# A change to a kernel

A Trainium2 kernel in Tile for eight cores. Each change is traced through the code before it is run; then its result is given, and at the end why.

## The inputs

From the reference program:

~~~python
D_MODEL = 1024
BATCH = 1
SEQ = 512
DEPTH = 4
N_MIXERS = 3
HEAD_DIM = 64
N_HEADS = D_MODEL // HEAD_DIM
Q_BLOCK = 128
NSA_KV_GROUPS = 4
NSA_CMP_LEN = 32
NSA_CMP_STRIDE = 16
NSA_CMP_HIDDEN = 256
NSA_SEL_LEN = 64
NSA_TOP_N = 16
NSA_WINDOW = 512
NSA_IN_DIM = N_HEADS * HEAD_DIM + 6 * NSA_KV_GROUPS * HEAD_DIM + 3 * N_HEADS
SB_IN_DIM = 3 * N_HEADS * HEAD_DIM
SWA_KV_HEADS = 2
SWA_WINDOW = 128
SWA_IN_DIM = (N_HEADS + 2 * SWA_KV_HEADS) * HEAD_DIM
D_FF = 2816
CONV_WIDTH = 3
RMS_EPS = 1e-6
NEG_INF = -1e30
SEL_FORCE = 1e4
N_NSA_LAYERS = (DEPTH + 2) // 3
N_SB_LAYERS = (DEPTH + 1) // 3
N_SWA_LAYERS = DEPTH // 3
kernel_name = "hybrid_nsa_stickbreak_swasink_convffn"
_drawn_inputs = setup_float32
def setup_float32(seed: int = 0) -> dict:
    key = jax.random.key(0)
    ks = jax.random.split(key, 20)
    f32 = jnp.float32
    hd = N_HEADS * HEAD_DIM
    def nrm(k, shape, fan_in):
        return jax.random.normal(k, shape, f32) * fan_in ** -0.5
    return {
        'x': jax.random.normal(ks[0], (BATCH, SEQ, D_MODEL), f32),
        'norm_g': 1.0 + 0.1 * jax.random.normal(ks[1], (DEPTH, 4, D_MODEL), f32),
        'nsa_w_in': nrm(ks[2], (N_NSA_LAYERS, D_MODEL, NSA_IN_DIM), D_MODEL),
        'nsa_cmp_pos': 0.1 * jax.random.normal(ks[3], (N_NSA_LAYERS, 2, NSA_CMP_LEN, HEAD_DIM), f32),
        'nsa_cmp_w1': nrm(ks[4], (N_NSA_LAYERS, 2, NSA_CMP_LEN * HEAD_DIM, NSA_CMP_HIDDEN), NSA_CMP_LEN * HEAD_DIM),
        'nsa_cmp_w2': nrm(ks[5], (N_NSA_LAYERS, 2, NSA_CMP_HIDDEN, HEAD_DIM), NSA_CMP_HIDDEN),
        'nsa_w_out': nrm(ks[6], (N_NSA_LAYERS, hd, D_MODEL), hd),
        'sb_w_in': nrm(ks[7], (N_SB_LAYERS, D_MODEL, SB_IN_DIM), D_MODEL),
        'sb_w_out': nrm(ks[8], (N_SB_LAYERS, hd, D_MODEL), hd),
        'swa_w_in': nrm(ks[9], (N_SWA_LAYERS, D_MODEL, SWA_IN_DIM), D_MODEL),
        'swa_sinks': 0.5 * jax.random.normal(ks[10], (N_SWA_LAYERS, N_HEADS), f32),
        'swa_w_out': nrm(ks[11], (N_SWA_LAYERS, hd, D_MODEL), hd),
        'ffn_w_up': nrm(ks[12], (DEPTH, D_MODEL, 2 * D_FF), D_MODEL),
        'ffn_conv_w': nrm(ks[13], (DEPTH, CONV_WIDTH, 2 * D_FF), CONV_WIDTH),
        'ffn_conv_b': 0.02 * jax.random.normal(ks[14], (DEPTH, 2 * D_FF), f32),
        'ffn_w_down': nrm(ks[15], (DEPTH, D_FF, D_MODEL), D_FF),
    }
def setup_float32(seed=0):
    import zlib
    import numpy as np
    out = dict(_drawn_inputs(seed))
    spreads = {}
    factors = {}
    for name, (base, spread) in spreads.items():
        noise = np.random.default_rng([zlib.crc32(name.encode()), seed]).standard_normal(out[name].shape)
        drawn = base * np.exp(spread * noise) if base else spread * noise
        out[name] = jnp.asarray(drawn.astype(out[name].dtype))
    for name, factor in factors.items():
        out[name] = (out[name] * factor).astype(out[name].dtype)
    return out
def setup_inputs():
    return {k: jnp.asarray(v).astype(jnp.bfloat16) for k, v in setup_float32(0).items()}
~~~

## The kernel

This version passes the check below. Parts that the changes do not touch are left out, as marked.

~~~python
import ml_dtypes
import numpy as np
import concourse.bass as bass
from concourse import mybir
BF = mybir.dt.bfloat16
F32 = mybir.dt.float32
ACTF = mybir.ActivationFunctionType
OP = mybir.AluOpType
AX = mybir.AxisListType
RG = [list(range(8))]
NEG = -1.0e30
D, S, H, DH, FF = 1024, 512, 16, 64, 2816
FC = FF // 8
EPS = 1e-6
JP = [128, 128, 96]
def input_shard_spec():
    return {"x": (None, ("core_a", "core_b", "hbm"), None)}
def _host_tables():
    p = np.arange(128)
    x = np.arange(512)
    ident = np.eye(128, dtype=np.float32)
    pair = (p[:, None] % 64 == p[None, :] % 64).astype(np.float32)
# ... lines 23 to 57 left out
def kernel(tc, ins, outs):
    nc = tc.nc
    out = outs[0]
    V, A, P, T, SP = nc.vector, nc.scalar, nc.gpsimd, nc.tensor, nc.sync
    from contextlib import ExitStack
    es = ExitStack()
    with es:
        const = es.enter_context(tc.sbuf_pool(name="const", bufs=1))
        wp = es.enter_context(tc.sbuf_pool(name="wp", bufs=1))
        st = es.enter_context(tc.sbuf_pool(name="st", bufs=1))
        land = es.enter_context(tc.sbuf_pool(name="land", bufs=1))
        psum = es.enter_context(tc.psum_pool(name="psum", bufs=8))
        def ps(shape=None, dt=F32):
            return psum.tile(shape or [128, 512], dt, name="ps", tag="ps")
        def tabset(n):
            tc.keep_in_program_order(A.preload_act_table_set(n))
        A.preload_act_table_set("natural_log_exp_and_others")
# ... lines 75 to 81 left out
        xb = const.tile([128, 512], BF, name="xb")
        for hf in range(2):
            SP.dma_start(out=xb[hf * 64:(hf + 1) * 64, :], in_=ins["x"][0, :, hf * 512:(hf + 1) * 512])
        pair = const.tile([128, 128], F32, name="pair")
        SP.dma_start(out=pair[:], in_=t_pair[:, :])
        def load_g(l, rows=(0, 4), g=None):
            if g is None:
                g = wp.tile([128, 4, 512], BF, name="g", tag="g", bufs=2)
            for hf in range(2):
                src = ins["norm_g"][l, rows[0]:rows[1], hf * 512:(hf + 1) * 512]
                SP.dma_start(out=g[hf * 64:(hf + 1) * 64, rows[0]:rows[1], :],
                             in_=src.unsqueeze(0).broadcast_to([64, rows[1] - rows[0], 512]))
            return g
        gts = {0: load_g(0, (0, 1))}
        bfc = const.tile([128, 1280], BF, name="bfc")
        SP.dma_start(out=bfc[:], in_=t_bfc[:, :])
        ident = bfc[:, 0:128]
# ... lines 99 to 104 left out
        nones = const.tile([128, 512], BF, name="nones")
        V.memset(nones[:], -1.0)
        def warm(n):
            if n:
                d = ps()
                for _ in range(n):
                    T.matmul(d[:], lhsT=nones[:, 0:128], rhs=nones[:], start=True, stop=True)
        def wslice(w, c0, n, nm, j=None):
            a = w[j, :, c0] if j is not None else w[:, c0]
            return a.rearrange("(k p) c -> p k c", p=128)
        def load_nsa_in(j, defer=False):
            w = wp.tile([128, 8, 518], BF, name="w_in", tag="w_in", bufs=1)
            W = ins["nsa_w_in"]
            kv = [1024 + t * 256 + (pid // 2) * 64 for t in range(6)]
            def ld(dst0, src0, n):
                SP.dma_start(out=w[:, :, dst0:dst0 + n],
                             in_=W[j, :, bass.ds(src0, n)].rearrange("(k p) c -> p k c", p=128))
# ... lines 122 to 126 left out
            def late():
                ld(384, kv[3], 64)
                ld(448, kv[5], 64)
                ld(512, 2560 + pid * 6, 6)
# ... lines 131 to 135 left out
        def load_nsa_cmp(j):
            w1 = wp.tile([128, 32, 256], BF, name="w1", tag="w1", bufs=1)
            for c in range(2):
                SP.dma_start(out=w1[c * 64:(c + 1) * 64, :, :],
                             in_=ins["nsa_cmp_w1"][j, c].rearrange("(l d) h -> d l h", d=64))
            w2 = wp.tile([128, 2, 2, 64], BF, name="w2", tag="w2", bufs=1)
            for c in range(2):
                SP.dma_start(out=w2[:, c, :, :], in_=ins["nsa_cmp_w2"][j, c].rearrange("(m p) d -> p m d", p=128))
            pos = wp.tile([32, 128], BF, name="pos", tag="pos", bufs=1)
            for c in range(2):
                SP.dma_start(out=pos[:, c * 64:(c + 1) * 64], in_=ins["nsa_cmp_pos"][j, c])
            return w1, w2, pos
        def load_sb_in():
            w = wp.tile([128, 8, 384], BF, name="w_in", tag="w_in", bufs=1)
            for t in range(3):
                SP.dma_start(out=w[:, :, t * 128:(t + 1) * 128],
                             in_=ins["sb_w_in"][0, :, bass.ds(t * 1024 + pid * 128, 128)].rearrange("(k p) c -> p k c", p=128))
            return w
        def load_swa_in():
            w = wp.tile([128, 8, 256], BF, name="w_in", tag="w_in", bufs=1)
            W = ins["swa_w_in"]
            kg = (pid // 4) * 64
            for d0, s0, n in [(0, pid * 128, 128), (128, 1024 + kg, 64), (192, 1152 + kg, 64)]:
                SP.dma_start(out=w[:, :, d0:d0 + n], in_=W[0, :, bass.ds(s0, n)].rearrange("(k p) c -> p k c", p=128))
            return w
        def load_wo(W, j):
            w = wp.tile([128, 8, 1024], BF, name="wo", tag="wo", bufs=1)
            SP.dma_start(out=w[:], in_=W[j].rearrange("(k p) c -> p k c", p=128))
            return w
        def load_up(l):
            w = wp.tile([128, 8, 2, FC], BF, name="wup", tag="wup", bufs=1)
            for gv in range(2):
                SP.dma_start(out=w[:, :, gv, :],
                             in_=ins["ffn_w_up"][l, :, bass.ds(gv * FF + pid * FC, FC)].rearrange("(k p) c -> p k c", p=128))
            return w
        def load_down(l, j):
            W = ins["ffn_w_down"][l].rearrange("(r q) c -> q r c", q=FC)
            w = wp.tile([128, 8, 1024], BF, name=f"wd{j}", tag=f"wd{j}", bufs=1)
            n = JP[j]
            SP.dma_start(out=w[0:n, :, :], in_=W[j * 128:j * 128 + n])
            return w
        WT = {}
        gates_n = [0]
        def gate(src, chain):
            gates_n[0] += 1
            t = const.tile([1, 8], BF, name=f"gate{gates_n[0]}")
            SP.dma_start(out=t[0:1, 0:2], in_=src)
            if chain:
                SP.dma_start(out=t[0:1, 4:6], in_=t[0:1, 0:2])
        mix_in = [lambda: load_nsa_in(0, True), load_sb_in, load_swa_in, lambda: load_nsa_in(1)]
        mix_out = [("nsa_w_out", 0), ("sb_w_out", 0), ("swa_w_out", 0), ("nsa_w_out", 1)]
        def fetch(what, l):
            if what == "in":
                WT["in", l] = mix_in[l]()
            elif what == "cmp":
                WT["cmp", l] = load_nsa_cmp(0 if l == 0 else 1)
            elif what == "wo":
                WT["wo", l] = load_wo(ins[mix_out[l][0]], mix_out[l][1])
            elif what == "up":
                WT["up", l] = load_up(l)
            elif what == "g":
                gts[l] = load_g(l)
            elif what == "g0":
                load_g(0, (1, 4), gts[0])
            elif what == "core":
                load_core()
            elif what == "cp":
                load_cp()
            else:
                WT[what, l] = load_down(l, what)
        plan = {
# ... lines 207 to 222 left out
        }
        def run_plan(seg, l, src):
            if plan[seg, l]:
                gate(src, seg in "XY")
                for what, ll in plan[seg, l]:
                    fetch(what, ll)
        fetch("in", 0)
        core = const.tile([128, 1600], F32, name="core")
        cbt = const.tile([128, 2, 4, 32], F32, name="cbt")
# ... lines 232 to 234 left out
        cp = const.tile([16, 2, FC], BF, name="cp")
        snk = const.tile([128, 2], BF, name="snk")
        sink = const.tile([128, 2], F32, name="sink")
        cpt = const.tile([128, 2, 3, 16], F32, name="cpt")
        def load_core():
            SP.dma_start(out=core[:], in_=t_core[bass.ds(pid, 1)].rearrange("o p f -> (o p) f"))
            SP.dma_start(out=cbt[:].rearrange("p a b c -> p (a b c)"), in_=t_cb[bass.ds(pid, 1)].rearrange("o p f -> (o p) f"))
        def load_cp():
            for gv in range(2):
                SP.dma_start(out=cp[0:12, gv, :], in_=ins["ffn_conv_w"][:, :, bass.ds(gv * FF + pid * FC, FC)].rearrange("l k c -> (l k) c"))
                SP.dma_start(out=cp[12:16, gv, :], in_=ins["ffn_conv_b"][:, bass.ds(gv * FF + pid * FC, FC)])
            SP.dma_start(out=snk[:], in_=ins["swa_sinks"][0:1, bass.ds(pid * 2, 2)].broadcast_to([128, 2]))
        def conv_params():
            V.tensor_copy(sink[:], snk[:])
            for gv in range(2):
                for j in range(3):
                    n = JP[j]
                    pt = ps([128, 16], BF)
                    T.transpose(pt[0:n, :], cp[:, gv, j * 128:j * 128 + n], ident[0:16, 0:16])
                    V.tensor_copy(cpt[0:n, gv, j, :], pt[0:n, :])
        ag = [land.tile([128, 8, 8, 64], BF, name=f"ag{k}") for k in range(2)]
        aa = [land.tile([128, 8, 64], BF, name=f"aa{k}") for k in range(2)]
        fa = [[land.tile([128, 8, 64], BF, name=f"fa{k}_{j}") for j in range(3)] for k in range(2)]
        fin = ag[0][:].rearrange("p r k f -> p r (k f)")
        shared = [b[:] for b in ag] + [b[:] for b in aa] + [t[:] for b in fa for t in b]
        cc = es.enter_context(tc.collective(replica_groups=RG, shared_outs=shared, sems=40))
        semi = [0]
        def exchange(dst, src, **kw):
            s = cc.sems[semi[0]]
            semi[0] += 1
            inc = cc.remote_dma_broadcast_einops(dst, src, remote_sem=s, **kw)
            cc.wait_inc(s, inc, acquire=[dst])
        h = st.tile([128, 512], F32, name="h", tag="h", bufs=2)
        P.tensor_copy(h[:], xb[:])
        def small(shape, nm, dt=F32):
            return st.tile(shape, dt, name=nm, tag=nm, bufs=2)
        def sumsq(src):
            junk = st.tile([128, 512], BF, name="sqj", tag="sqj", bufs=1)
            ss = small([128, 1], "ss")
            A.activation(junk[:], src, ACTF.Square, accum_out=ss[:])
            return ss
        eps_t = const.tile([128, 1], F32, name="eps_t")
        V.memset(eps_t[:], EPS)
        nag = [0]
        def prenorm_gather(h, g_ap, first=False):
            warm(8 if first else 3)
            ss = sumsq(h[:])
            hg = st.tile([128, 512], BF, name="hg", tag="hg", bufs=2)
            V.tensor_tensor(hg[:], h[:], g_ap, OP.mult)
            pr = ps([128, 64])
            T.matmul(pr[:], lhsT=ss[:].to_broadcast([128, 128]), rhs=pair[:, 0:64], start=True, stop=True)
            ln = small([128, 64], "ln64")
            A.activation(ln[:], pr[:], ACTF.Ln, bias=eps_t[:], scale=1.0 / D)
            rs = small([128, 64], "rs64")
            A.activation(rs[:], ln[:], ACTF.Exp, scale=-0.5)
            pt = ps([128, 4, 2, 64], BF)
            for c in range(4):
                T.transpose(pt[:, c, :, :].rearrange("p a b -> p (a b)"), hg[:, c * 128:(c + 1) * 128], ident)
            hs = st.tile([128, 8, 64], BF, name="hs", tag="hs", bufs=2)
            for hf in range(2):
                V.tensor_tensor(hs[:, hf * 4:(hf + 1) * 4, :], pt[:, :, hf, :],
                                rs[:].unsqueeze(1).broadcast_to([128, 4, 64]), OP.mult)
            if first:
                gate(hs[0:1, 0, 0:2], False)
                WT["late"]()
            warm(18 if first else 18)
            buf = ag[nag[0] % 2]
            nag[0] += 1
            exchange(buf[:], hs[:], repeat="R p k f -> S p R k f")
            return buf
        def postnorm(u, h, g_ap):
            warm(3)
            ss = sumsq(u[:])
            ug = st.tile([128, 512], F32, name="ug", tag="ug", bufs=1)
            V.tensor_tensor(ug[:], u[:], g_ap, OP.mult)
            pr = ps([128, 1])
            T.matmul(pr[:], lhsT=pair[:], rhs=ss[:], start=True, stop=True)
            warm(6)
            ln = small([128, 1], "ln1")
            A.activation(ln[:], pr[:], ACTF.Ln, bias=eps_t[:], scale=1.0 / D)
            rs = small([128, 1], "rs1")
            A.activation(rs[:], ln[:], ACTF.Exp, scale=-0.5)
            hn = st.tile([128, 512], F32, name="h", tag="h", bufs=2)
            V.scalar_tensor_tensor(hn[:], ug[:], rs[:], h[:], OP.mult, OP.add)
            return hn
        def proj_cm(hb, w, c0, n, toks=True):
            o = ps()
            for k in range(8):
                T.matmul(o[0:n, :], lhsT=w[:, k, c0:c0 + n], rhs=hb[:, :, k, :], start=(k == 0), stop=(k == 7))
            return o
        def proj_pair(hb, w, c0, c1):
            o = ps()
            for k in range(8):
                for t, c in ((0, c0), (1, c1)):
                    T.matmul(o[t * 64:(t + 1) * 64, :], lhsT=w[:, k, c:c + 64], rhs=hb[:, :, k, :], start=(k == 0), stop=(k == 7))
            return o
        def proj_tm(hb, w, c0, n, i):
            o = ps()
            for k in range(8):
                for r in range(2):
                    T.matmul(o[r * 64:(r + 1) * 64, 0:n], lhsT=hb[:, 2 * i + r, k, :], rhs=w[:, k, c0:c0 + n],
                             start=(k == 0), stop=(k == 7))
            return o
        def act_tile(nm, shape, dt=BF, bufs=1):
            return st.tile(shape, dt, name=nm, tag=nm, bufs=bufs)
        def max_cols(Sps, bias, m):
            junk = st.tile([128, 512], BF, name="mxj", tag="mxj", bufs=2)
            n = Sps.shape[-1]
            V.tensor_tensor_reduce(junk[:, 0:n], Sps, bias, 1.0, -1.0e29, OP.add, OP.max, m)
        def out_proj(oT, cnt):
            dst = aa[cnt % 2]
            exchange(dst[:], oT[:], rearrange="R p (S f) -> S p R f", sizes={"f": 64})
            if cnt == 0:
                conv_params()
            run_plan("X", cnt, oT[0:1, 0:2])
            wo = WT["wo", cnt]
            warm(3)
            u = ps()
            for r in range(8):
                for hf in range(2):
                    T.matmul(u[hf * 64:(hf + 1) * 64, :], lhsT=dst[:, r, :], rhs=wo[:, r, hf * 512:(hf + 1) * 512],
                             start=(r == 0), stop=(r == 7))
            return u
        def nsa(hb, w, cnt):
            qT = act_tile("qT", [128, 512])
            qsT = act_tile("qsT", [128, 512])
            kT = act_tile("kT", [128, 512])
            cT = act_tile("cT", [128, 512])
            pc = proj_cm(hb, w, 256, 128)
            A.copy(cT[:], pc[:])
            run_plan("M", cnt, cT[0:1, 0:2])
            pq = proj_cm(hb, w, 0, 128)
            A.mul(qT[:], pq[:], 0.125)
            pk = proj_cm(hb, w, 128, 128)
            V.tensor_copy(kT[:], pk[:])
            pqs = ps()
            T.matmul(pqs[:], lhsT=swap, rhs=qT[:], start=True, stop=True)
            V.tensor_copy(qsT[:], pqs[:])
            vv = act_tile("vv", [128, 4, 2, 65])
            V.memset(vv[:, :, :, 64:65], 1.0)
            ge = act_tile("ge", [128, 4, 6], F32)
            def vproj(i2):
                pv = ps([128, 2, 256])
                for i in range(2):
                    for k in range(8):
                        for r in range(2):
                            T.matmul(pv[r * 64:(r + 1) * 64, i, 0:134], lhsT=hb[:, 4 * i2 + 2 * i + r, k, :], rhs=w[:, k, 384:518],
                                     start=(k == 0), stop=(k == 7))
                for i in range(2):
                    A.copy(vv[:, 2 * i2 + i, :, 0:64], pv[:, i, 0:128].rearrange("p (b d) -> p b d", b=2))
                A.activation(ge[:, 2 * i2:2 * i2 + 2, :], pv[:, :, 128:134], ACTF.Exp, scale=-1.0)
            qsrc = {(0, 1): qT[0:64], (1, 1): qsT[0:64], (0, 2): qsT[64:128], (1, 2): qT[64:128],
                    (0, 0): qT[0:64], (1, 0): qsT[0:64]}
            ksrc = {1: kT[0:64], 2: kT[64:128]}
            NM, PT = {}, {}
            SG = ((0, 2), (1,), (3,))
            PG = ((0,), (1, 3), (2,))
            Mx = {hh: small([128, 2, 4], "m8") for hh in range(2)}
            for hh in range(2):
                for b in (1, 2):
                    PT[hh, b] = [None] * 4
            def s_grp(hh, grp):
                sp_ = {b: ps() for b in (1, 2)}
                off = 0
                for i in grp:
                    n = (i + 1) * 128
                    for b in (1, 2):
                        T.matmul(sp_[b][:, off:off + n], lhsT=qsrc[hh, b][:, i * 128:(i + 1) * 128], rhs=ksrc[b][:, 0:n],
                                 start=True, stop=True)
                    for b in (1, 2):
                        max_cols(sp_[b][:, off:off + n], bm[hh][:, 512 - n:512], Mx[hh][:, b - 1, i:i + 1])
                    off += n
            def negmax(hh):
                nm = small([128, 2, 4], "nm8", BF)
                for b in range(2):
                    V.scalar_tensor_tensor(nm[:, b, :], Mx[hh][:, b, :], -1.0, col[hh][:, 4:8], OP.mult, OP.add)
                NM[hh] = nm
            def p_grp_k(hh, grp):
                tp = {b: ps() for b in (1, 2)}
                off = 0
                for j in grp:
                    n = 512 - 128 * j
                    for b in (1, 2):
                        T.matmul(tp[b][:, off:off + n], lhsT=ksrc[b][:, j * 128:(j + 1) * 128], rhs=qsrc[hh, b][:, j * 128:512],
                                 start=(off == 0), stop=False, skip_group_check=True)
                    off += n
                return tp
            def p_grp_m(hh, grp, tp):
# ... lines 423 to 435 left out
                for j in grp:
                    n = 512 - 128 * j
                    for b in (1, 2):
                        pt = st.tile([128, n], BF, name=f"pt{j}", tag=f"pt{j}", bufs=4)
# ... lines 440 to 443 left out
            def compress_a():
                w1, w2, pos = WT["cmp", cnt]
                posT = act_tile("posT", [128, 32], BF)
                pp = ps([128, 32], BF)
                T.transpose(pp[:], pos[:], ident[0:32, 0:32])
                V.tensor_copy(posT[:], pp[:])
                flat = act_tile("flat", [128, 32, 31])
                for lo in range(2):
                    win = cT[:, lo * 16:lo * 16 + 496].rearrange("p (n l) -> p l n", l=16)
                    P.tensor_tensor(flat[:, lo * 16:(lo + 1) * 16, :], win,
                                    posT[:, lo * 16:(lo + 1) * 16].unsqueeze(2).broadcast_to([128, 16, 31]), OP.add)
                return flat
# ... lines 456 to 473 left out
            def compress_c():
                w1, w2, pos = WT["cmp", cnt]
                pck = ps([64, 32])
                pcv = ps([32, 64])
                for m in range(2):
                    T.matmul(pck[:, 0:31], lhsT=w2[:, 0, m, :], rhs=hid[:, 0, m, 0:31], start=(m == 0), stop=(m == 1))
                for m in range(2):
                    T.matmul(pcv[0:31, :], lhsT=hid[:, 1, m, 0:31], rhs=w2[:, 1, m, :], start=(m == 0), stop=(m == 1))
                A.copy(ckT[:, 0:31], pck[:, 0:31])
                A.copy(cv[0:31, 0:64], pcv[0:31, :])
            def cmp_s():
                m = small([128, 2, 4], "mc")
                sp_ = ps([128, 2, 4, 32])
                for hh in range(2):
                    for i in range(4):
                        T.matmul(sp_[:, hh, i, 0:31], lhsT=qsrc[hh, 0][:, i * 128:(i + 1) * 128], rhs=ckT[:, 0:31], start=True, stop=True)
                sc = small([128, 2, 4, 32], "sc")
                V.tensor_tensor(sc[:, :, :, 0:31], sp_[:, :, :, 0:31], cbt[:, :, :, 0:31], OP.add)
                V.tensor_reduce(m[:], sc[:, :, :, 0:31], axis=AX.X, op=OP.max)
                nm = small([128, 2, 4], "nmc", BF)
                V.tensor_scalar(nm[:], m[:], -1.0e29, -1.0, OP.max, OP.mult)
                NM["c"] = nm
            def cmp_p():
# ... lines 497 to 506 left out
                for hh in range(2):
                    pt = st.tile([32, 512], BF, name="ptc", tag="ptc", bufs=2)
# ... lines 509 to 527 left out
            Os = {}
            def pv(i, hh, b):
                for j in range(i + 1):
                    T.matmul(Os[i][:, hh * 3 + b, :], lhsT=PT[hh, b][j][:, (i - j) * 128:(i - j + 1) * 128],
                             rhs=vv[:, j, b - 1, :], start=(j == 0), stop=(j == i))
            def pv_cmp(i, hh):
                T.matmul(Os[i][:, hh * 3, :], lhsT=PT[hh, 0][0:31, i * 128:(i + 1) * 128], rhs=cv[0:31, :], start=True, stop=True)
            ons = {}
            def normalize(i, hh):
                cf = small([128, 3], f"cf{hh}")
                o3 = Os[i][:, hh * 3:hh * 3 + 3, :]
                V.scalar_tensor_tensor(cf[:], o3[:, :, 64], 1e-30, ge[:, i, hh * 3:hh * 3 + 3], OP.max, OP.mult)
                V.reciprocal(cf[:], cf[:])
                if hh == 0:
                    on = st.tile([128, 3, 2, 64], BF, name="on", tag="on", bufs=4)
                    ons[i] = on
                V.tensor_tensor(ons[i][:, :, hh, :], o3[:, :, 0:64], cf[:].unsqueeze(2).broadcast_to([128, 3, 64]), OP.mult)
# ... lines 545 to 549 left out
            for i in range(4):
                Os[i] = ps([128, 6, 65])
                for b in (1, 2):
                    pv(i, 0, b)
                pv_cmp(i, 0)
                pv_cmp(i, 1)
                normalize(i, 0)
            po = ps()
            for i in range(4):
                for b in (1, 2):
                    pv(i, 1, b)
                normalize(i, 1)
                if i > 0:
                    fin_tile(po, ons[i - 1], i - 1, oT)
            fin_tile(po, ons[3], 3, oT)
            return out_proj(oT, cnt)
        def fin_tile(po, on, i, oT):
            for b in range(3):
                T.matmul(po[:, i * 128:(i + 1) * 128], lhsT=on[:, b, :, :].rearrange("p h d -> p (h d)"), rhs=ident,
                         start=(b == 0), stop=(b == 2))
            A.copy(oT[:, i * 128:(i + 1) * 128], po[:, i * 128:(i + 1) * 128])
        def sb(hb, w, cnt):
            qT = act_tile("qT", [128, 512])
            kT = act_tile("kT", [128, 512])
            pq = proj_cm(hb, w, 0, 128)
            A.mul(qT[:], pq[:], 0.125)
            run_plan("M", cnt, qT[0:1, 0:2])
            pk = proj_cm(hb, w, 128, 128)
            V.tensor_copy(kT[:], pk[:])
            v = act_tile("v", [128, 4, 128])
            for i in range(4):
                pv = proj_tm(hb, w, 256, 128, i)
                V.tensor_copy(v[:, i, :], pv[:, 0:128])
            zs, sps = {}, {}
            for hh in range(2):
                q, k = qT[hh * 64:(hh + 1) * 64], kT[hh * 64:(hh + 1) * 64]
                big = [ps(), ps(), ps()]
                zt = [big[0][:, :], big[1][:, 0:384], big[2][:, 0:256], big[1][:, 384:512]]
                for j in range(4):
                    n = 512 - 128 * j
                    T.matmul(zt[j], lhsT=k[:, j * 128:(j + 1) * 128], rhs=q[:, j * 128:512], start=(j < 3), stop=True, skip_group_check=True)
                    T.matmul(zt[j][:, 0:128], lhsT=ident, rhs=mstrict, start=False, stop=True, skip_group_check=True)
                zs[hh] = zt
            for hh in range(2):
                for j in range(4):
                    n = 512 - 128 * j
                    s_ = st.tile([128, n], BF, name=f"pt{j}", tag=f"pt{j}", bufs=4)
                    A.activation(s_[:], zs[hh][j], ACTF.Softplus)
                    sps[hh, j] = s_
            tabset("natural_log_exp_and_others")
            aT = {}
            for hh in range(2):
                for j in (3, 2, 1, 0):
                    n = 512 - 128 * j
                    zt = zs[hh][j]
                    for jj in range(3, j, -1):
                        T.matmul(zt[:, (jj - j) * 128:], lhsT=nones[:, 0:128], rhs=sps[hh, jj][:], start=False, stop=True, skip_group_check=True)
                    T.matmul(zt, lhsT=ntri, rhs=sps[hh, j][:], start=False, stop=True, skip_group_check=True)
            for hh in range(2):
                for j in (3, 2, 1, 0):
                    n = 512 - 128 * j
                    a_ = st.tile([128, n], BF, name=f"pt{j}", tag=f"pt{j}", bufs=4)
                    A.activation(a_[:], zs[hh][j], ACTF.Exp)
                    aT[hh, j] = a_
            po = ps()
            for hh in range(2):
                for j in range(4):
                    T.matmul(po[hh * 64:(hh + 1) * 64, j * 128:512], lhsT=v[:, j, hh * 64:(hh + 1) * 64], rhs=aT[hh, j][:],
                             start=(j == 0), stop=(j == 3))
            oT = act_tile("oT", [128, 512])
            V.tensor_copy(oT[:], po[:])
            return out_proj(oT, cnt)
        def swa(hb, w, cnt):
            qT = act_tile("qT", [128, 512])
            kT = act_tile("kT", [128, 512])
            pq = proj_cm(hb, w, 0, 128)
            A.mul(qT[:], pq[:], 0.125)
            run_plan("M", cnt, qT[0:1, 0:2])
            pk = proj_pair(hb, w, 128, 128)
            V.tensor_copy(kT[:], pk[:])
            v = act_tile("vS", [128, 4, 65])
            V.memset(v[:, :, 64:65], 1.0)
            for i in range(4):
                pv = proj_tm(hb, w, 192, 64, i)
                V.tensor_copy(v[:, i, 0:64], pv[:, 0:64])
            PT, sk = {}, {}
            for hh in range(2):
                q, k = qT[hh * 64:(hh + 1) * 64], kT[hh * 64:(hh + 1) * 64]
                m = small([128, 4], "m4")
                for i in range(4):
                    sp_ = ps()
                    x0 = 128 if i == 0 else 0
                    T.matmul(sp_[:, x0:256], lhsT=q[:, i * 128:(i + 1) * 128], rhs=k[:, (i - 1) * 128 + x0:(i + 1) * 128], start=True, stop=True)
                    max_cols(sp_[:, x0:256], bsw[hh][:, x0:256], m[:, i:i + 1])
                skt = small([128, 4], "skt")
                V.tensor_scalar(skt[:], col[hh][:, 0:4], sink[:, hh:hh + 1], None, OP.add)
                ma = small([128, 4], "ma4")
                V.tensor_tensor(ma[:], m[:], col[hh][:, 4:8], OP.subtract)
                V.tensor_tensor(ma[:], ma[:], skt[:], OP.max)
                nm = small([128, 4], "nm4", BF)
                V.tensor_scalar(nm[:], ma[:], -1.0, None, OP.mult)
                V.tensor_tensor(skt[:], skt[:], nm[:], OP.add)
                es_ = small([128, 4], "esk")
                A.activation(es_[:], skt[:], ACTF.Exp)
                sk[hh] = es_
                pts = []
                for j in range(4):
                    tp = ps()
                    n = 256 if j < 3 else 128
                    T.matmul(tp[:, 0:n], lhsT=k[:, j * 128:(j + 1) * 128], rhs=q[:, j * 128:j * 128 + n], start=True, stop=False)
                    T.matmul(tp[:, 0:128], lhsT=ident, rhs=mdiag, start=False, stop=False)
                    if j < 3:
                        T.matmul(tp[:, 128:256], lhsT=ident, rhs=mlow, start=False, stop=False)
# ... lines 663 to 665 left out
                    pt = st.tile([128, 512 - 128 * (j % 2)], BF, name=f"pt{j % 2}", tag=f"pt{j % 2}", bufs=4)
                    A.activation(pt[:, 0:n], tp[:, 0:n], ACTF.Exp, bias=col[hh][:, j:j + 1])
                    pts.append(pt)
                PT[hh] = pts
            oT = act_tile("oT", [128, 512])
            po = ps()
            for i in range(4):
                O = ps([128, 2, 65])
                for hh in range(2):
                    js = [i - 1, i] if i else [0]
                    for j in js:
                        T.matmul(O[:, hh, :], lhsT=PT[hh][j][:, (i - j) * 128:(i - j + 1) * 128], rhs=v[:, j, :],
                                 start=(j == js[0]), stop=(j == i))
                cf = small([128, 2], "cf2")
                for hh in range(2):
                    V.tensor_tensor(cf[:, hh:hh + 1], O[:, hh, 64:65], sk[hh][:, i:i + 1], OP.add)
                V.reciprocal(cf[:], cf[:])
                on = st.tile([128, 2, 64], BF, name="on2", tag="on2", bufs=2)
                V.tensor_tensor(on[:], O[:, :, 0:64], cf[:].unsqueeze(2).broadcast_to([128, 2, 64]), OP.mult)
                T.matmul(po[:, i * 128:(i + 1) * 128], lhsT=on[:].rearrange("p h d -> p (h d)"), rhs=ident, start=True, stop=True)
            V.tensor_copy(oT[:], po[:])
            return out_proj(oT, cnt)
        def ffn(hb, l, wup):
            dsts = fa[l % 2]
            for j in range(3):
                n = JP[j]
                ys = []
                for gv in (1, 0):
                    o = ps()
                    for k in range(8):
                        T.matmul(o[0:n, :], lhsT=wup[:, k, gv, j * 128:j * 128 + n], rhs=hb[:, :, k, :], start=(k == 0), stop=(k == 7))
                    y = st.tile([128, 512], F32, name="y", tag="y", bufs=4)
                    c = lambda t: cpt[0:n, gv, j, t:t + 1]
                    A.activation(y[0:n, :], o[0:n, :], ACTF.Identity, bias=c(12 + l), scale=c(3 * l + 2))
                    V.scalar_tensor_tensor(y[0:n, 1:], o[0:n, 0:511], c(3 * l + 1), y[0:n, 1:], OP.mult, OP.add)
                    if j == 0 and gv == 1:
                        run_plan("F", l, y[0:1, 0:1].bitcast(BF))
                    V.scalar_tensor_tensor(y[0:n, 2:], o[0:n, 0:510], c(3 * l), y[0:n, 2:], OP.mult, OP.add)
                    ys.append(y)
                sg = st.tile([128, 512], F32, name="sg", tag="sg", bufs=2)
                A.activation(sg[0:n, :], ys[1][0:n, :], ACTF.Silu)
                gT = st.tile([128, 512], BF, name="gT", tag="gT", bufs=2)
                V.tensor_tensor(gT[0:n, :], sg[0:n, :], ys[0][0:n, :], OP.mult)
                exchange(dsts[j][0:n], gT[0:n, :], rearrange="R p (S f) -> S p R f", sizes={"f": 64})
            tabset("natural_log_exp_and_others")
            run_plan("Y", l, gT[0:1, 0:2])
            wd = [WT[j, l] for j in range(3)]
            u = ps()
            for j in range(3):
                n = JP[j]
                for r in range(8):
                    for hf in range(2):
                        T.matmul(u[hf * 64:(hf + 1) * 64, :], lhsT=dsts[j][0:n, r, :], rhs=wd[j][0:n, r, hf * 512:(hf + 1) * 512],
                                 start=(j == 0 and r == 0), stop=(j == 2 and r == 7))
            return u
        for l in range(4):
            g = gts[l]
            hb = prenorm_gather(xb if l == 0 else h, g[:, 0, :], l == 0)
            if l == 1:
                tabset("softplus")
            if l in (0, 3):
                u = nsa(hb, WT["in", l], l)
            elif l == 1:
                u = sb(hb, WT["in", l], l)
            else:
                u = swa(hb, WT["in", l], l)
            h = postnorm(u, h, g[:, 1, :])
            hb = prenorm_gather(h, g[:, 2, :])
            tabset("silu_and_others")
            u = ffn(hb, l, WT["up", l])
            h = postnorm(u, h, g[:, 3, :])
        hf16 = st.tile([128, 512], BF, name="hf16", tag="hg", bufs=2)
        V.tensor_copy(hf16[:], h[:])
        exchange(fin, hf16[:], repeat="R p f -> S p R f")
        for hf in range(2):
            SP.dma_start(out=out[0, :, hf * 512:(hf + 1) * 512].rearrange("(r p) f -> p r f", p=64),
                         in_=fin[hf * 64:(hf + 1) * 64, :, :])
~~~

## The check

Each version is built for the chip and then run in the instruction-level simulator with its race detector on. The run must end, and the outputs must be finite and agree with the reference within bounds. A version can fail by a data race, a semaphore race, a deadlock, NaN or inf, wrong values, a read of memory that it has not written, or a refusal by the build. The simulator fills memory that was never written with NaN and refuses most reads of bytes that still belong to an earlier tile. Tile gives a tile its slot at its first write; tiles of one tag take their slots in the order in which the code first writes them, while other ready work may be reordered; a deadlock over slots is found when the kernel is built.

## Change 1, to the kernel above

~~~diff
--- before.py
+++ after.py
@@ -178,7 +178,7 @@
         gates_n = [0]
         def gate(src, chain):
             gates_n[0] += 1
-            t = const.tile([1, 8], BF, name=f"gate{gates_n[0]}")
+            t = const.tile([1, 8], src.dtype, name=f"gate{gates_n[0]}")
             SP.dma_start(out=t[0:1, 0:2], in_=src)
             if chain:
                 SP.dma_start(out=t[0:1, 4:6], in_=t[0:1, 0:2])
@@ -252,11 +252,10 @@
                     pt = ps([128, 16], BF)
                     T.transpose(pt[0:n, :], cp[:, gv, j * 128:j * 128 + n], ident[0:16, 0:16])
                     V.tensor_copy(cpt[0:n, gv, j, :], pt[0:n, :])
-        ag = [land.tile([128, 8, 8, 64], BF, name=f"ag{k}") for k in range(2)]
+        ag = [[land.tile([128, 8, 4, 64], BF, name=f"ag{k}_{a}") for a in range(2)] for k in range(2)]
         aa = [land.tile([128, 8, 64], BF, name=f"aa{k}") for k in range(2)]
         fa = [[land.tile([128, 8, 64], BF, name=f"fa{k}_{j}") for j in range(3)] for k in range(2)]
-        fin = ag[0][:].rearrange("p r k f -> p r (k f)")
-        shared = [b[:] for b in ag] + [b[:] for b in aa] + [t[:] for b in fa for t in b]
+        shared = [b[:] for x in ag for b in x] + [b[:] for b in aa] + [t[:] for b in fa for t in b]
         cc = es.enter_context(tc.collective(replica_groups=RG, shared_outs=shared, sems=40))
         semi = [0]
         def exchange(dst, src, **kw):
@@ -276,65 +275,103 @@
         eps_t = const.tile([128, 1], F32, name="eps_t")
         V.memset(eps_t[:], EPS)
         nag = [0]
-        def prenorm_gather(h, g_ap, first=False):
-            warm(8 if first else 3)
-            ss = sumsq(h[:])
-            hg = st.tile([128, 512], BF, name="hg", tag="hg", bufs=2)
-            V.tensor_tensor(hg[:], h[:], g_ap, OP.mult)
+        KK = (0, 4, 1, 5, 2, 6, 3, 7)
+        def big(nm):
+            return st.tile([128, 512], F32, name=nm, tag="y", bufs=5)
+        def rstd_row(v):
             pr = ps([128, 64])
-            T.matmul(pr[:], lhsT=ss[:].to_broadcast([128, 128]), rhs=pair[:, 0:64], start=True, stop=True)
+            T.matmul(pr[:], lhsT=v[:].to_broadcast([128, 128]), rhs=pair[:, 0:64], start=True, stop=True)
             ln = small([128, 64], "ln64")
             A.activation(ln[:], pr[:], ACTF.Ln, bias=eps_t[:], scale=1.0 / D)
             rs = small([128, 64], "rs64")
             A.activation(rs[:], ln[:], ACTF.Exp, scale=-0.5)
-            pt = ps([128, 4, 2, 64], BF)
-            for c in range(4):
-                T.transpose(pt[:, c, :, :].rearrange("p a b -> p (a b)"), hg[:, c * 128:(c + 1) * 128], ident)
-            hs = st.tile([128, 8, 64], BF, name="hs", tag="hs", bufs=2)
-            for hf in range(2):
-                V.tensor_tensor(hs[:, hf * 4:(hf + 1) * 4, :], pt[:, :, hf, :],
+            return rs
+        def gather(halves, rs, first=False):
+            pts = []
+            for a in range(2):
+                pt = ps([128, 2, 128], BF)
+                for c in range(2):
+                    T.transpose(pt[:, c, :], halves[a][:, c * 128:(c + 1) * 128], ident)
+                pts.append(pt)
+            buf = ag[nag[0] % 2]
+            nag[0] += 1
+            for a in range(2):
+                hs = st.tile([128, 4, 64], BF, name="hs", tag="hs", bufs=4)
+                V.tensor_tensor(hs[:], pts[a][:].rearrange("p c (h t) -> p (c h) t", h=2),
                                 rs[:].unsqueeze(1).broadcast_to([128, 4, 64]), OP.mult)
+                exchange(buf[a][:], hs[:], repeat="R p k f -> S p R k f")
             if first:
                 gate(hs[0:1, 0, 0:2], False)
                 WT["late"]()
-            warm(18 if first else 18)
-            buf = ag[nag[0] % 2]
-            nag[0] += 1
-            exchange(buf[:], hs[:], repeat="R p k f -> S p R k f")
-            return buf
-        def postnorm(u, h, g_ap):
-            warm(3)
-            ss = sumsq(u[:])
-            ug = st.tile([128, 512], F32, name="ug", tag="ug", bufs=1)
-            V.tensor_tensor(ug[:], u[:], g_ap, OP.mult)
+            warm(14)
+            return [buf[i // 4][:, :, i % 4, :] for i in range(8)]
+        def first_gather(xb, g_ap):
+            warm(8)
+            ss = sumsq(xb[:])
+            hg = st.tile([128, 512], BF, name="hg", tag="hg", bufs=2)
+            V.tensor_tensor(hg[:], xb[:], g_ap, OP.mult)
+            rs = rstd_row(ss)
+            return ss, gather([hg[:, 0:256], hg[:, 256:512]], rs, True)
+        def prep(h, g_pre, g_post):
+            hG = st.tile([128, 512], F32, name="hG", tag="hG", bufs=1)
+            P.tensor_tensor(hG[:], h[:], g_pre, OP.mult)
+            gg = st.tile([128, 512], F32, name="gg", tag="gg", bufs=1)
+            P.tensor_tensor(gg[:], g_pre, g_post, OP.mult)
+            return hG, gg
+        def rstd_col(ss):
             pr = ps([128, 1])
             T.matmul(pr[:], lhsT=pair[:], rhs=ss[:], start=True, stop=True)
-            warm(6)
             ln = small([128, 1], "ln1")
             A.activation(ln[:], pr[:], ACTF.Ln, bias=eps_t[:], scale=1.0 / D)
             rs = small([128, 1], "rs1")
             A.activation(rs[:], ln[:], ACTF.Exp, scale=-0.5)
+            return rs
+        def seam(u, h, shh, g_post, pre, after):
+            hG, gg = pre
+            warm(3)
+            ss = sumsq(u[:])
+            ug = big("ug")
+            V.tensor_tensor(ug[:], u[:], g_post, OP.mult)
+            ss2 = sumsq(ug[:])
+            uG = big("uG")
+            V.tensor_tensor(uG[:], u[:], gg[:], OP.mult)
+            rs = rstd_col(ss)
+            warm(5)
+            hu = small([128, 1], "hu")
+            junk = st.tile([128, 512], BF, name="mxj", tag="mxj", bufs=2)
+            V.tensor_tensor_reduce(junk[:], ug[:], h[:], 2.0, 0.0, OP.mult, OP.add, hu[:])
+            v1 = small([128, 1], "v1")
+            V.scalar_tensor_tensor(v1[:], ss2[:], rs[:], hu[:], OP.mult, OP.add)
+            v2 = small([128, 1], "v2")
+            V.scalar_tensor_tensor(v2[:], v1[:], rs[:], shh[:], OP.mult, OP.add)
+            t = st.tile([128, 512], BF, name="hg", tag="hg", bufs=2)
+            for a in range(2):
+                sl = slice(a * 256, (a + 1) * 256)
+                V.scalar_tensor_tensor(t[:, sl], uG[:, sl], rs[:], hG[:, sl], OP.mult, OP.add)
+            rs2 = rstd_row(v2)
+            hb = gather([t[:, 0:256], t[:, 256:512]], rs2)
             hn = st.tile([128, 512], F32, name="h", tag="h", bufs=2)
             V.scalar_tensor_tensor(hn[:], ug[:], rs[:], h[:], OP.mult, OP.add)
-            return hn
-        def proj_cm(hb, w, c0, n, toks=True):
-            o = ps()
-            for k in range(8):
-                T.matmul(o[0:n, :], lhsT=w[:, k, c0:c0 + n], rhs=hb[:, :, k, :], start=(k == 0), stop=(k == 7))
-            return o
-        def proj_pair(hb, w, c0, c1):
-            o = ps()
-            for k in range(8):
-                for t, c in ((0, c0), (1, c1)):
-                    T.matmul(o[t * 64:(t + 1) * 64, :], lhsT=w[:, k, c:c + 64], rhs=hb[:, :, k, :], start=(k == 0), stop=(k == 7))
-            return o
-        def proj_tm(hb, w, c0, n, i):
-            o = ps()
-            for k in range(8):
+            shn = sumsq(hn[:])
+            after()
+            return hn, shn, hb
+        def proj_pairs(hb, specs):
+            os_ = [ps() for _ in specs]
+            for part in range(2):
+                for o, (fn, n) in zip(os_, specs):
+                    for kk in range(part * 4, part * 4 + 4):
+                        for r0, lhsT in fn(KK[kk]):
+                            T.matmul(o[r0:r0 + lhsT.shape[-1], :], lhsT=lhsT, rhs=hb[kk], start=(kk == 0), stop=(kk == 7))
+            return os_
+        def cols(w, c0, n):
+            return (lambda k: [(0, w[:, k, c0:c0 + n])], n)
+        def cols2(w, c0, c1):
+            return (lambda k: [(0, w[:, k, c0:c0 + 64]), (64, w[:, k, c1:c1 + 64])], 128)
+        def proj_tm(hb, w, c0, n, i, o):
+            for kk in range(8):
                 for r in range(2):
-                    T.matmul(o[r * 64:(r + 1) * 64, 0:n], lhsT=hb[:, 2 * i + r, k, :], rhs=w[:, k, c0:c0 + n],
-                             start=(k == 0), stop=(k == 7))
-            return o
+                    T.matmul(o[r * 64:(r + 1) * 64, :], lhsT=hb[kk][:, 2 * i + r, :], rhs=w[:, KK[kk], c0:c0 + n],
+                             start=(kk == 0), stop=(kk == 7))
         def act_tile(nm, shape, dt=BF, bufs=1):
             return st.tile(shape, dt, name=nm, tag=nm, bufs=bufs)
         def max_cols(Sps, bias, m):
@@ -360,12 +397,11 @@
             qsT = act_tile("qsT", [128, 512])
             kT = act_tile("kT", [128, 512])
             cT = act_tile("cT", [128, 512])
-            pc = proj_cm(hb, w, 256, 128)
+            pc, pq = proj_pairs(hb, [cols(w, 256, 128), cols(w, 0, 128)])
             A.copy(cT[:], pc[:])
             run_plan("M", cnt, cT[0:1, 0:2])
-            pq = proj_cm(hb, w, 0, 128)
-            A.mul(qT[:], pq[:], 0.125)
-            pk = proj_cm(hb, w, 128, 128)
+            V.tensor_scalar(qT[:], pq[:], 0.125, None, OP.mult)
+            (pk,) = proj_pairs(hb, [cols(w, 128, 128)])
             V.tensor_copy(kT[:], pk[:])
             pqs = ps()
             T.matmul(pqs[:], lhsT=swap, rhs=qT[:], start=True, stop=True)
@@ -376,10 +412,7 @@
             def vproj(i2):
                 pv = ps([128, 2, 256])
                 for i in range(2):
-                    for k in range(8):
-                        for r in range(2):
-                            T.matmul(pv[r * 64:(r + 1) * 64, i, 0:134], lhsT=hb[:, 4 * i2 + 2 * i + r, k, :], rhs=w[:, k, 384:518],
-                                     start=(k == 0), stop=(k == 7))
+                    proj_tm(hb, w, 384, 134, 2 * i2 + i, pv[:, i, 0:134])
                 for i in range(2):
                     A.copy(vv[:, 2 * i2 + i, :, 0:64], pv[:, i, 0:128].rearrange("p (b d) -> p b d", b=2))
                 A.activation(ge[:, 2 * i2:2 * i2 + 2, :], pv[:, :, 128:134], ACTF.Exp, scale=-1.0)
@@ -571,14 +604,14 @@
         def sb(hb, w, cnt):
             qT = act_tile("qT", [128, 512])
             kT = act_tile("kT", [128, 512])
-            pq = proj_cm(hb, w, 0, 128)
+            pq, pk = proj_pairs(hb, [cols(w, 0, 128), cols(w, 128, 128)])
             A.mul(qT[:], pq[:], 0.125)
             run_plan("M", cnt, qT[0:1, 0:2])
-            pk = proj_cm(hb, w, 128, 128)
             V.tensor_copy(kT[:], pk[:])
             v = act_tile("v", [128, 4, 128])
             for i in range(4):
-                pv = proj_tm(hb, w, 256, 128, i)
+                pv = ps()
+                proj_tm(hb, w, 256, 128, i, pv[:, 0:128])
                 V.tensor_copy(v[:, i, :], pv[:, 0:128])
             zs, sps = {}, {}
             for hh in range(2):
@@ -622,15 +655,15 @@
         def swa(hb, w, cnt):
             qT = act_tile("qT", [128, 512])
             kT = act_tile("kT", [128, 512])
-            pq = proj_cm(hb, w, 0, 128)
+            pq, pk = proj_pairs(hb, [cols(w, 0, 128), cols2(w, 128, 128)])
             A.mul(qT[:], pq[:], 0.125)
             run_plan("M", cnt, qT[0:1, 0:2])
-            pk = proj_pair(hb, w, 128, 128)
             V.tensor_copy(kT[:], pk[:])
             v = act_tile("vS", [128, 4, 65])
             V.memset(v[:, :, 64:65], 1.0)
             for i in range(4):
-                pv = proj_tm(hb, w, 192, 64, i)
+                pv = ps()
+                proj_tm(hb, w, 192, 64, i, pv[:, 0:64])
                 V.tensor_copy(v[:, i, 0:64], pv[:, 0:64])
             PT, sk = {}, {}
             for hh in range(2):
@@ -689,23 +722,24 @@
             dsts = fa[l % 2]
             for j in range(3):
                 n = JP[j]
-                ys = []
-                for gv in (1, 0):
-                    o = ps()
-                    for k in range(8):
-                        T.matmul(o[0:n, :], lhsT=wup[:, k, gv, j * 128:j * 128 + n], rhs=hb[:, :, k, :], start=(k == 0), stop=(k == 7))
-                    y = st.tile([128, 512], F32, name="y", tag="y", bufs=4)
+                ys = {}
+                sp = {gv: cols(wup[:, :, gv, :], j * 128, n) for gv in (0, 1)}
+                if j == 0:
+                    os_ = dict(zip((0, 1), proj_pairs(hb, [sp[0], sp[1]])))
+                for gv in (0, 1):
+                    o = os_[gv] if j == 0 else proj_pairs(hb, [sp[gv]])[0]
+                    y = big("y")
                     c = lambda t: cpt[0:n, gv, j, t:t + 1]
                     A.activation(y[0:n, :], o[0:n, :], ACTF.Identity, bias=c(12 + l), scale=c(3 * l + 2))
                     V.scalar_tensor_tensor(y[0:n, 1:], o[0:n, 0:511], c(3 * l + 1), y[0:n, 1:], OP.mult, OP.add)
-                    if j == 0 and gv == 1:
-                        run_plan("F", l, y[0:1, 0:1].bitcast(BF))
+                    if j == 0 and gv == 0:
+                        run_plan("F", l, y[0:1, 0:2])
                     V.scalar_tensor_tensor(y[0:n, 2:], o[0:n, 0:510], c(3 * l), y[0:n, 2:], OP.mult, OP.add)
-                    ys.append(y)
-                sg = st.tile([128, 512], F32, name="sg", tag="sg", bufs=2)
-                A.activation(sg[0:n, :], ys[1][0:n, :], ACTF.Silu)
+                    if gv == 0:
+                        sg = big("sg")
+                        A.activation(sg[0:n, :], y[0:n, :], ACTF.Silu)
                 gT = st.tile([128, 512], BF, name="gT", tag="gT", bufs=2)
-                V.tensor_tensor(gT[0:n, :], sg[0:n, :], ys[0][0:n, :], OP.mult)
+                V.tensor_tensor(gT[0:n, :], sg[0:n, :], y[0:n, :], OP.mult)
                 exchange(dsts[j][0:n], gT[0:n, :], rearrange="R p (S f) -> S p R f", sizes={"f": 64})
             tabset("natural_log_exp_and_others")
             run_plan("Y", l, gT[0:1, 0:2])
@@ -718,9 +752,8 @@
                         T.matmul(u[hf * 64:(hf + 1) * 64, :], lhsT=dsts[j][0:n, r, :], rhs=wd[j][0:n, r, hf * 512:(hf + 1) * 512],
                                  start=(j == 0 and r == 0), stop=(j == 2 and r == 7))
             return u
+        shh, hb = first_gather(xb, gts[0][:, 0, :])
         for l in range(4):
-            g = gts[l]
-            hb = prenorm_gather(xb if l == 0 else h, g[:, 0, :], l == 0)
             if l == 1:
                 tabset("softplus")
             if l in (0, 3):
@@ -729,14 +762,25 @@
                 u = sb(hb, WT["in", l], l)
             else:
                 u = swa(hb, WT["in", l], l)
-            h = postnorm(u, h, g[:, 1, :])
-            hb = prenorm_gather(h, g[:, 2, :])
-            tabset("silu_and_others")
+            g = gts[l]
+            pre = prep(h, g[:, 2, :], g[:, 1, :])
+            h, shh, hb = seam(u, h, shh, g[:, 1, :], pre, lambda: tabset("silu_and_others"))
             u = ffn(hb, l, WT["up", l])
-            h = postnorm(u, h, g[:, 3, :])
-        hf16 = st.tile([128, 512], BF, name="hf16", tag="hg", bufs=2)
-        V.tensor_copy(hf16[:], h[:])
-        exchange(fin, hf16[:], repeat="R p f -> S p R f")
-        for hf in range(2):
-            SP.dma_start(out=out[0, :, hf * 512:(hf + 1) * 512].rearrange("(r p) f -> p r f", p=64),
-                         in_=fin[hf * 64:(hf + 1) * 64, :, :])
+            if l < 3:
+                pre = prep(h, gts[l + 1][:, 0, :], g[:, 3, :])
+                h, shh, hb = seam(u, h, shh, g[:, 3, :], pre, lambda: None)
+        ss = sumsq(u[:])
+        ug = big("ug")
+        V.tensor_tensor(ug[:], u[:], gts[3][:, 3, :], OP.mult)
+        rs = rstd_col(ss)
+        fin = [ag[0][a][:].rearrange("p r k f -> p r (k f)") for a in range(2)]
+        for a in range(2):
+            sl = slice(a * 256, (a + 1) * 256)
+            ho = st.tile([128, 256], BF, name="ho", tag="hs", bufs=4)
+            V.scalar_tensor_tensor(ho[:], ug[:, sl], rs[:], h[:, sl], OP.mult, OP.add)
+            exchange(fin[a], ho[:], repeat="R p f -> S p R f")
+        for a in range(2):
+            for hf in range(2):
+                c0 = hf * 512 + a * 256
+                SP.dma_start(out=out[0, :, c0:c0 + 256].rearrange("(r p) f -> p r f", p=64),
+                             in_=fin[a][hf * 64:(hf + 1) * 64, :, :])
~~~

### Trace

1. The hunks, in order.
 - `gate`: the tile dtype becomes `src.dtype`.
 - `ag` becomes 2×2 tiles of [128,8,4,64]; `fin` moves to the end; `shared` follows.
 - Norm code: `prenorm_gather` and `postnorm` become `first_gather`, `prep`, `seam`, `gather`. Tags touched: "y" (5), "hG", "gg", "hs" (4), "hg", "mxj", "ss", "hu", "v1", "v2".
 - Projections: `proj_pairs`, `cols`, `cols2`, and a `proj_tm` that takes its output.
 - `nsa`, `sb`, `swa` use them; `qT` in `nsa` comes from VectorE.
 - `ffn`: gate/value order swapped, `sg` shares tag "y", the "F" gate source becomes `y[0:1, 0:2]`.
 - Main loop: `seam` after each half layer, and a two-part final exchange.

2. Gate dtype. The M and X sources are BF; "F" is now two F32 values into an F32 [1,8] tile, so the DMA does not cast. Does the read race with the in-place conv? The next `V.scalar_tensor_tensor(y[0:n, 2:], ...)` writes from column 2, and the DMA reads columns 0 and 1, already final after the write of `y[0:n, 1:]`. Closed.

3. Chunk order. Partition hf*64+t, column c*128+q holds channel hf*512+c*128+q. After the transpose, half a has `pt[q, c', h*64+t]`, and `"p c (h t) -> p (c h) t"` gives position 2c'+h, which is chunk 4h+2a+c'. Position 0 is 0, 1 is 4, 2 is 1, 3 is 5; for a=1 they are 2, 6, 3, 7. This equals `KK`. `buf[i // 4][:, :, i % 4, :]` is [128,8,64], 512 moving columns. Strides 128 and 64 with h=2 merge. Correct.

4. Projections. In `proj_pairs` each output has its own bank, with start at kk=0 and stop at kk=7, so interleaving by part clears no other group's bits. `cols2` writes rows 0 and 64, different quadrants, which the Trainium skill's PSUM page treats as independent zero regions. In `vproj`, i=1 starts after i=0 has finished in the same bank, so the cleared bits belong to a completed sum. Token blocks: 2*(2*i2+i)+r equals the former 4*i2+2*i+r. For `wup[:, :, gv, :]`, `w[:, k, c0:c0+n]` is [128,n], and n=96 at j=2 writes `o[0:96]`.

5. Algebra of `seam`. The new h is h + ug·rs, with partial square sum shh + 2·rs·(ug·h) + rs²·ss2. `hu` carries the factor 2.0, `v1 = ss2*rs + hu`, `v2 = v1*rs + shh`. `rs` is equal on both half-rows of a token because `pair[:]` sums p and p+64, so v2 is a valid half-sum for `rstd_row`. `t = u*g_pre*g_post*rs + h*g_pre`, the wanted pre-norm input. For layer 0, shh comes from `xb`, identical to `h`. Post-norm indices are 1 and 3; pre-norm indices are 2 and the next layer's 0. Right.

6. Tag "ss" has `bufs=2` in `small`, but three values appear: `shh` held from before, `ss`, `ss2`. Is this a slot cycle? `shh` is read only by v2, which needs v1, which needs `ss2`; if `ss2` had to take that slot, it would never be granted. The other slot belongs to `ss`, whose last reader is `T.matmul(pr[:], lhsT=pair[:], rhs=ss[:], ...)` in `rstd_col`, needing only `ss` and a bank. That matmul is on another engine and may run ahead of the blocked ScalarE write. Slots come from a free pool as tiles are released, so `ss2` takes the slot of `ss`. The Ln after it sits on ScalarE, but the release does not need Ln. After v1, `ss2` frees a slot, and `shn` finds one. Each later seam repeats this. It closes, with dependence on free-pool allocation rather than rotation.

7. Tag "y", 5 slots. A seam takes `ug`, `uG`; ffn takes y(gv=0), sg, y(gv=1) per j. `uG` ends at `t`, `ug` at `hn`, and y(gv=0) at Silu. With both seam tiles live, three remain, exactly one j trip; nothing waits on a later tile. Tag "h" with 2: `hn` needs one slot beside `h`, and the older one was last read in the previous seam. "hG" and "gg" have one slot each, rewritten only after the previous seam's `t` and `uG`. "g" has two: g of l and of l+1 are both live at the post-ffn seam, which fits.

8. PSUM slots. In a seam: `u`, warm tiles, two `pr`, two `pt`: at most 8 without a circular hold. `u` is released after `ug`, `uG` and the first `sumsq`. In ffn j=0 two outputs are held. `sb` takes its six score banks only after `pq`, `pk` and the `pv` tiles, all of which drain independently.

9. SBUF. `hG` and `gg` add 4096 bytes; "ug" goes (−2048), and "y"/"sg" go from 6 to 5 tiles (−2048). "hs" is 2×1024 against 4×512. The rest is a few small columns, so growth is small.

10. Exchanges and `sems=40`. Gathers: 1 first, 4 pre-ffn, 3 post-ffn, each two exchanges: 16. Output: 4. FFN: 12. Final: 2. Total 34. No semaphore is reused.

11. Remote reuse of `ag`. Gather indices run 0 to 7, the last in `ag[1]`; the final exchange writes `ag[0]`, last filled by gather 6 for layer 3's mixer. Can a peer overwrite it while it is still read? The peer's final send depends on its `u`, needing every core's FFN exchanges, which follow that core's out_proj exchange, whose `oT` depends on q, k, c and v projections of all chunks. Between gathers k and k+2 an out or FFN exchange plays the same part, and the last FFN piece j=2 needs the last read of hb. Both halves a are covered. Ordered by data.

12. Operand legality. `prep` on GpSimd reads `h` and `g`, both SBUF. `ug` and `uG` read one PSUM operand each. The hs multiply has PSUM `pt` and SBUF `rs`. `tensor_tensor_reduce` has the argument order of `max_cols`, with an F32 `hu` as accumulator; only the discarded junk is BF. Could a low-precision check object? The accumulating target is F32, as with the Square into BF junk with F32 `accum_out`.

13. Tables and first writers. Ln and Exp of a seam are traced before `after()` sets Silu; softplus is set after the layer-0 seam. `g[:, 2, :]` is read after `nsa` returns, where the earlier code read `g[:, 1, :]` just as early; the plan lines are left out. `gts[l + 1]` is read after `ffn(l)`, as before. `WT["late"]()` still precedes `vproj`. `big` inside `sb` is local to it. The final `fin[a]` is [128,8,256], matching `ho` and the 256-column output slices.

14. Weighing: no fault follows from the printed lines. The riskiest new access is `ss2` under the two-slot "ss" tag; the `rstd_col` matmul that frees `ss` closes it. The second risk, the BF junk of an add-reduction, is closed by F32 `hu`. The forecast is a pass, with some residue on slot scheduling.

Verdict before the run: it passes the check (chance of passing: 73 in 100).

### Result

The version passed the check.

## Why change 1 passed

A near version produced NaN or inf:

~~~text
concourse.bass_interp.WorkerFailure: Worker process crashed during simulation: 4 (exit code 1)
Worker 4 raised bass_rust.NonfiniteError: y_2145 has 1 nan elements, 50%
~~~

From that version to this one:

~~~diff
--- before.py
+++ after.py
@@ -179,5 +179,5 @@
         def gate(src, chain):
             gates_n[0] += 1
-            t = const.tile([1, 8], BF, name=f"gate{gates_n[0]}")
+            t = const.tile([1, 8], src.dtype, name=f"gate{gates_n[0]}")
             SP.dma_start(out=t[0:1, 0:2], in_=src)
             if chain:
@@ -734,5 +734,5 @@
                     V.scalar_tensor_tensor(y[0:n, 1:], o[0:n, 0:511], c(3 * l + 1), y[0:n, 1:], OP.mult, OP.add)
                     if j == 0 and gv == 0:
-                        run_plan("F", l, y[0:1, 0:1].bitcast(BF))
+                        run_plan("F", l, y[0:1, 0:2])
                     V.scalar_tensor_tensor(y[0:n, 2:], o[0:n, 0:510], c(3 * l), y[0:n, 2:], OP.mult, OP.add)
                     if gv == 0:
~~~

The place that could most easily have broken is the "F" gate, a DMA that only orders weight loads. The near version read `y[0:1, 0:1].bitcast(BF)`: one F32 element seen as two BF elements. One of those is the low half of the F32 bits. When its bits 14 to 7 are all ones and a lower bit is set, it reads as a BF NaN, although the F32 value is finite. The message fits: `y_2145 has 1 nan elements, 50%` is one of two elements, in a tile named `y`, on worker 4.

`run_plan("F", l, y[0:1, 0:2])` passes two genuine F32 values, so no half word is examined as a number. `src.dtype` goes with it: an F32 source into a BF tile would be a cast, which the Trainium skill's DMA page allows only on DMAs issued from GpSimd, and this one is on `SP`.

The rule, a finiteness check on what the DMA reads, in the dtype of the view it reads through, comes from the message. The kernel first shown has the same bitcast and passed, protected only by its values: there the first tile was `gv == 1`, here `gv == 0`. No printed line computes with the gate tile, so on a chip a NaN pattern would likely be copied harmlessly; not run.

The trace in hindsight. The forecast was right. Step 2 came nearest: it noted that F32 goes to F32 without a cast and that columns 0 and 1 are final, but it asked only about a race. It never asked what the removed bitcast exposes, the one fault the near run shows.

One false line: step 1, "`seam` after each half layer". There are eight half layers and seven seams; the tail after layer 3's `ffn` has its own norm.

The recounts of 34 semaphores, the chunk order, the five "y" slots and the byte changes hold. The pass settles the "ss" slot doubt in step 6 and the BF junk doubt in step 12. Step 13 leaned on the left-out plan lines.

To carry over. When a change alters which tile a dummy ordering DMA reads, check whether a bitcast makes half of an F32 word be read as BF: its bits can spell NaN for some data while the F32 value is finite.
